# A change to a kernel

A Trainium2 kernel in Tile. Each change is traced through the code before it is run; then its result is given, and at the end why.

## The inputs

From the reference program:

~~~python
D_MODEL = 1024
BATCH = 1
SEQ = 512
DEPTH = 2
MEM_LEN = 256
GRID_W = 64
CHUNK = 128
Q_BLOCK = 128
EPS = 1e-6
GM_GROUPS = 4
GM_GROUP_DIM = 128
GM_WIDTH = GM_GROUPS * GM_GROUP_DIM
HEAD_DIM = 64
N_Q_HEADS = 8
N_KV_HEADS = 2
Q_PER_KV = N_Q_HEADS // N_KV_HEADS
ATT_WIDTH = N_Q_HEADS * HEAD_DIM
KV_WIDTH = N_KV_HEADS * HEAD_DIM
ROPE_THETA = 10000.0
MIX_WIDTH = GM_WIDTH + ATT_WIDTH
IN_WIDTH = 2 * GM_WIDTH + ATT_WIDTH + 2 * KV_WIDTH
SPLITS = (GM_WIDTH, 2 * GM_WIDTH, 2 * GM_WIDTH + ATT_WIDTH, 2 * GM_WIDTH + ATT_WIDTH + KV_WIDTH)
X_HEADS = 4
X_HEAD_DIM = D_MODEL // X_HEADS
N_EXPERTS = 16
EC_FACTOR = 2
EXPERT_FF = 1024
kernel_name = 'hybrid_gmlp_gqa_ec_encoder'
_drawn_inputs = setup_inputs
def setup_inputs(seed: int = 0) -> dict:
    key = jax.random.key(seed)
    ks = jax.random.split(key, 24)
    def nrm(k, shape, scale):
        return jax.random.normal(k, shape, jnp.float32) * scale
    def gain(k, shape):
        return 1.0 + 0.05 * jax.random.normal(k, shape, jnp.float32)
    L, D = DEPTH, D_MODEL
    return {
        'x': nrm(ks[0], (BATCH, SEQ, D), 1.0),
        'mem': nrm(ks[1], (BATCH, MEM_LEN, D), 1.0),
        'mix_norm_g': gain(ks[2], (L, D)),
        'w_in': nrm(ks[3], (L, D, IN_WIDTH), D ** -0.5),
        'gm_v_norm_g': gain(ks[4], (L, GM_WIDTH)),
        'gm_w_s': nrm(ks[5], (L, GM_GROUPS, CHUNK, CHUNK), CHUNK ** -0.5),
        'gm_b_s': gain(ks[6], (L, GM_GROUPS, CHUNK)),
        'q_norm_g': gain(ks[7], (L, HEAD_DIM)),
        'k_norm_g': gain(ks[8], (L, HEAD_DIM)),
        'branch_norm_g': gain(ks[9], (L, 2, GM_WIDTH)),
        'w_out': nrm(ks[10], (L, MIX_WIDTH, D), MIX_WIDTH ** -0.5),
        'xattn_norm_g': gain(ks[11], (L, D)),
        'mem_norm_g': gain(ks[12], (D,)),
        'xattn_w_q': nrm(ks[13], (L, D, D), D ** -0.5),
        'xattn_w_kv': nrm(ks[14], (L, D, 2 * D), D ** -0.5),
        'xattn_w_o': nrm(ks[15], (L, D, D), D ** -0.5),
        'ffn_norm_g': gain(ks[16], (L, D)),
        'w_router': nrm(ks[17], (L, D, N_EXPERTS), D ** -0.5),
        'w_gate': nrm(ks[18], (L, N_EXPERTS, D, EXPERT_FF), D ** -0.5),
        'w_up': nrm(ks[19], (L, N_EXPERTS, D, EXPERT_FF), D ** -0.5),
        'w_down': nrm(ks[20], (L, N_EXPERTS, EXPERT_FF, D), EXPERT_FF ** -0.5),
        'final_norm_g': gain(ks[21], (D,)),
    }
def setup_inputs(seed=0):
    import zlib
    import numpy as np
    out = dict(_drawn_inputs(seed))
    spreads = {}
    factors = {'xattn_norm_g': 5.971, 'mem_norm_g': 5.861, 'ffn_norm_g': 2.703}
    for name, (base, spread) in spreads.items():
        noise = np.random.default_rng([zlib.crc32(name.encode()), seed]).standard_normal(out[name].shape)
        drawn = base * np.exp(spread * noise) if base else spread * noise
        out[name] = jnp.asarray(drawn.astype(out[name].dtype))
    for name, factor in factors.items():
        out[name] = (out[name] * factor).astype(out[name].dtype)
    return out
~~~

## The kernel

This version passes the check below. Parts that the changes do not touch are left out, as marked.

~~~python
import functools
import itertools
import math
from contextlib import ExitStack
import numpy as np
import concourse.bass as bass
import concourse.mybir as mybir
F32 = mybir.dt.float32
F32R = mybir.dt.float32r
I32 = mybir.dt.int32
BF16 = mybir.dt.bfloat16
AF = mybir.ActivationFunctionType
ALU = mybir.AluOpType
AX = mybir.AxisListType
PSUM = bass.MemoryType.PSUM
P = 128
D = 1024
S = 512
L = 2
M = 256
TT = S // P
KD = D // P
NE = 16
CAP = 64
FF = 1024
NH = 8
EPS = 1e-6
def build(tc, a, out):
    nc = tc.nc
    es = ExitStack()
    ent = es.enter_context
    def pool(stack, name, bufs=1, **kw):
        return stack.enter_context(tc.tile_pool(name=name, bufs=bufs, reuse_waits="tile", **kw))
    base = pool(es, "base")
    wk = pool(es, "wk", 2)
    RD, RM = 4, 15
    kvp = pool(es, "kvp", 2, side="right")
    KV_FROM = 2
    ring, spare, loads = [None], [False], [0]
    ps = ent(tc.tile_pool(name="ps", bufs=4, space=PSUM))
    def bank(tag):
        return ps.tile([P, 512], F32, name=tag, tag=tag, bufs=4 if tag == "acc" else 2)
    turn = [0]
    def bank2():
        turn[0] ^= 1
        return bank("ms"[turn[0]])
    def slot(shape, dt, nm):
        loads[0] += 1
        if spare[0] and loads[0] % 8 == 0:
            return kvp.tile(shape, dt, name=nm, tag="k")
        return ring[0].tile(shape, dt, name=nm, tag="w")
    def load(src, b, c):
        t = slot([P, b, c], F32, "w")
        nc.sync.dma_start(t, src)
        return t
    def split_ps(p, hi, lo, col=None):
        if col is None:
            first = nc.scalar.activation(hi, p, AF.Copy)
            nc.vector.tensor_tensor(lo, p, hi.bitcast(F32), op=ALU.subtract)
        else:
            first = nc.scalar.activation(hi, p, AF.Copy, scale=col)
            nc.vector.scalar_tensor_tensor(lo, p, col, hi.bitcast(F32), op0=ALU.mult, op1=ALU.subtract)
        return first
    def mm3(o, lh, ll, rh, rl, start, stop):
        nc.tensor.matmul(o, lh, rh, start=start, stop=False)
        nc.tensor.matmul(o, lh, rl, start=False, stop=False)
        nc.tensor.matmul(o, ll, rh, start=False, stop=stop)
    def sumsq(dst, src, n):
        j = wk.tile([P, 512], BF16, name="junk", bufs=1)
        return nc.scalar.activation(j[:, 0:n], src, AF.Square, accum_out=dst)
    def rstd_from(dst, ssq, n, more=None):
        sh = list(ssq.shape)
        w = max(math.prod(sh[1:]), TT)
        if len(sh) == 2:
            v, t = (wk.tile([P, w], F32, name=nm, tag=f"{nm}{w}")[:, 0:sh[1]] for nm in ("nv", "nt"))
        else:
            v, t = (wk.tile(sh, F32, name=nm, tag=f"{nm}{w}") for nm in ("nv", "nt"))
        vec = nc.vector
        if more is None:
            vec.tensor_scalar(v, ssq, n * EPS, None, op0=ALU.add)
        else:
            vec.scalar_tensor_tensor(v, ssq, n * EPS, more, op0=ALU.add, op1=ALU.add)
        y = dst.bitcast(I32)
        vec.tensor_scalar(y, v.bitcast(I32), 1, None, op0=ALU.arith_shift_right)
        vec.tensor_scalar(y, y, -1, 0x5F3759DF, op0=ALU.mult, op1=ALU.add)
        vec.tensor_tensor(t, dst, dst, op=ALU.mult)
        vec.tensor_tensor(t, t, v, op=ALU.mult)
        vec.scalar_tensor_tensor(t, t, -10 / 3, t, op0=ALU.add, op1=ALU.mult)
        vec.scalar_tensor_tensor(dst, t, 5.0, dst, op0=ALU.add, op1=ALU.mult)
        c = 3 / 8 * n ** 0.5
        vec.scalar_tensor_tensor(t, dst, -9 / 128 * c, dst, op0=ALU.mult, op1=ALU.mult)
        vec.tensor_tensor(t, t, v, op=ALU.mult)
        return vec.scalar_tensor_tensor(dst, t, 1.5 * c, dst, op0=ALU.add, op1=ALU.mult)
    pe = [None]
    def warm(n, after):
        p = bank("acc")
        for _ in range(n):
            nosync(nc.tensor.matmul(p[:, 0:P], ident, ident, start=True, stop=True), after, "fills a wait")
    def x_stats():
        return (wk.tile([P, 2, TT], F32, name="ssq_x", tag="ssq_x"), wk.tile([P, TT], F32, name="r_x", tag="r_x"))
    def half_sumsq(ssq, t, half, src=None):
        return sumsq(ssq[:, half, t:t + 1], (x if src is None else src)[:, t, half * 512:(half + 1) * 512], 512)
    def tsl(t):
        return slice(t * P, (t + 1) * P)
    def nosync(after, before, why):
        tc.add_manual_dep(after.ins, before.ins.name,
                          mybir.DependencyInfo(mybir.DependencyClass.NoSync, mybir.DependencyReason.DATA), reason=why)
    WARM = (10, (2, 1, 1, 1, 1, 1, 1, 1), 2, 1)
    x = base.tile([P, TT, D], F32, name="x")
    xin = a["x"].rearrange("(t p) d -> p t d", p=P)
    nc.sync.dma_start(x[:, 0], xin[:, 0])
    ident = base.tile([P, P], F32, name="ident")
    nc.scalar.dma_start(ident, a["cst"][:, 0:P])
    cols = base.tile([P, 80], F32, name="cols")
    nc.scalar.dma_start(cols, a["cols"])
    rkc = base.tile([P, P + 1], F32, name="rkc")
    earlier, slots = rkc[:, 0:P], rkc[:, P:]
    wrt = base.tile([P, KD, L * NE], F32, name="wrt")
    sel = base.tile([P, L, NE], F32, name="sel")
    ones = base.tile([P, 1], F32, name="ones")
    nc.vector.memset(ones, 1.0)
    ones_b = base.tile([P, 64], BF16, name="ones_b")
    nc.vector.memset(ones_b, 1.0)
    C_MIX, C_XAT, C_FFN, C_BR, C_MEM, C_BS = 0, 16, 32, 48, 64, 72
    def col(base_, l, k):
        return cols[:, base_ + l * 8 + k:base_ + l * 8 + k + 1]
    def x_transposed(hs, t, halves=(0, 1), tag=None):
        for half in halves:
            p = bank(tag) if tag else bank2()
            for kk in range(4):
                k = half * 4 + kk
                nc.tensor.transpose(p[:, tsl(kk)], x[:, t, tsl(k)], ident)
            p3 = p.rearrange("p (k s) -> p k s", k=4)
            last = split_ps(p3, hs[half][0][:, :, tsl(t)], hs[half][1][:, :, tsl(t)])
        return last
    def aT_tiles(aTp):
        return [(aTp.tile([P, 4, S], F32R, name="ah", tag="aT"), aTp.tile([P, 4, S], F32R, name="al", tag="aT"))
                for _ in range(2)]
    def stream(wp, src, c0, width, gain=None):
        kp = 2048 // width
        n = 512 // width
        v = src.rearrange("(k p) c -> p k c", p=P)
        nk = v.shape[1]
        for k0 in range(0, nk, kp):
            wt = load(v[:, k0:k0 + kp, c0:c0 + width], kp, width)
            yield from split_w(wp, wt, k0, gain)
    def split_sb(src, hi, lo, eng):
        nc.scalar.activation(hi, src, AF.Copy)
        eng.tensor_tensor(lo, src, hi.bitcast(F32), op=ALU.subtract)
    def split_w(wp, wt, k0, gain=None, eng=None):
        kp, width = wt.shape[1], wt.shape[2]
        n = 512 // width
        for s0 in range(0, kp, n):
            hi = wp.tile([P, n, width], F32R, name="wh", tag="wh")
            lo = wp.tile([P, n, width], F32R, name="wl", tag="wl")
            for i in range(n):
                if eng is not None:
                    split_sb(wt[:, s0 + i], hi[:, i], lo[:, i], eng)
                else:
                    split_ps(wt[:, s0 + i], hi[:, i], lo[:, i],
                             None if gain is None else col(gain[0], gain[1], k0 + s0 + i))
            yield [(k0 + s0 + i, hi[:, i], lo[:, i]) for i in range(n)]
    def tok_group(wp, tag, aT, src, c0, width, evac, gain=None, post=None, mids=(), by=None, parts=None):
        mids = list(mids)
        banks = [bank(tag) if tag else bank2() for _ in range(TT)]
        nk = src.shape[0] // P
        def mm(part, t):
            for k, wh, wl in part:
                h, lo = aT[k // 4]
                mm3(banks[t][:, 0:width], h[:, k % 4, tsl(t)], lo[:, k % 4, tsl(t)], wh, wl, k == 0, k == nk - 1)
        held = []
        for part in parts or stream(wp, src, c0, width, gain):
            if post is not None and part[-1][0] >= nk - 2 * len(part):
                held += part
                if part[-1][0] < nk - 1:
# ... lines 176 to 187 left out
            if mids:
                for _ in range(-(-len(mids) // ((by or nk - 2) - part[-1][0]))):
                    mids.pop(0)()
        for t in range(TT):
            evac(t, banks[t][:, 0:width])
    mem_src = a["mem"].rearrange("(t p) d -> p t d", p=P)
    def kv_tiles():
        spare[0] = False
        return kvp.tile([P, KD, M], F32, name="KT", tag="k"), kvp.tile([P, 2, D], F32, name="V", tag="k")
    rm = base.tile([P, 2], F32, name="rm")
    def mem_stats(mem):
        ssm = wk.tile([P, 2, 2], F32, name="ssm")
        for t in range(2):
            for half in range(2):
                half_sumsq(ssm, t, half, mem)
        rstd_from(rm, ssm[:, 0], D, ssm[:, 1])
    def mem_scaled(mem, eng):
        for t in range(2):
            eng.tensor_scalar(mem[:, t], mem[:, t], rm[:, t:t + 1], None, op0=ALU.mult)
    def mem_turned(mem, mTs, k2):
        p = bank2()
        for i in range(2):
            for t in range(2):
                nc.tensor.transpose(p[:, tsl(i * 2 + t)], mem[:, t, tsl(2 * k2 + i)], ident)
        for i in range(2):
            k = 2 * k2 + i
            split_ps(p[:, i * M:(i + 1) * M], mTs[0][:, k], mTs[1][:, k], col(C_MEM, 0, k))
    def kv_stream(wp, l, q):
        return stream(wp, a["xattn_w_kv"][l], q * 512, 512)
    def k_group(wp, n, mTs, KT, parts):
        ac = [bank("acc") for _ in range(4)]
        for part in parts:
            for k, wh, wl in part:
                for c in range(4):
                    mm3(ac[c][:, 0:M], wh[:, tsl(c)], wl[:, tsl(c)], mTs[0][:, k], mTs[1][:, k], k == 0, k == KD - 1)
        for c in range(4):
            nc.scalar.copy(KT[:, n * 4 + c], ac[c][:, 0:M])
    def v_group(wp, n, mTs, V, parts):
        ac = [bank("acc") for _ in range(2)]
        for part in parts:
            for k, wh, wl in part:
                for c in range(2):
                    mm3(ac[c], mTs[0][:, k, tsl(c)], mTs[1][:, k, tsl(c)], wh, wl, k == 0, k == KD - 1)
        for c in range(2):
            nc.scalar.copy(V[:, c, n * 512:(n + 1) * 512], ac[c])
    class Final:
        def __init__(self):
            (a01, self.r), (b01, _) = x_stats(), x_stats()
            self.ssq = [a01[:, 0], a01[:, 1], b01[:, 0], b01[:, 1]]
            o = [slot([P, 2, D], F32, "o") for _ in range(2)]
            self.o = [o[t // 2][:, t % 2] for t in range(TT)]
        def load_gain(self):
            self.fg = slot([P, D], F32, "fg")
            nc.sync.dma_start(self.fg, a["fg"])
        def added(self, c0, cw, t):
            i = (0, 512, 768).index(c0)
            sumsq(self.ssq[i][:, t:t + 1], x[:, t, c0:c0 + cw], cw)
            if i == 2 and t in (0, TT - 1):
                self.scale(0 if t == 0 else 1, t + 1)
        def scale(self, t0, t1):
# ... lines 248 to 261 left out
    for l in range(L):
        dense = ExitStack()
        wps = ExitStack()
        wp = pool(wps, f"wp{l}", 3)
        aTp = pool(dense, f"aT{l}", 4)
        s2 = ExitStack()
        ring[0] = pool(s2, f"ringd{l}", RD, side="right")
        atp = pool(s2, f"atp{l}", 2)
        s1 = ExitStack()
        at = pool(s1, f"at{l}")
        hT = aT_tiles(aTp)
        ssq, rx = x_stats()
        kv_w = [load(a["w_in"][l].rearrange("(k p) c -> p k c", p=P)[:, 0:4, 1536:1792], 4, 256)]
        if l == 0:
            for t in range(1, TT):
                nc.sync.dma_start(x[:, t], xin[:, t])
        kv_w.append(load(a["w_in"][l].rearrange("(k p) c -> p k c", p=P)[:, 4:8, 1536:1792], 4, 256))
        if l == 0:
            nc.scalar.dma_start(rkc, a["cst"][:, P:])
# ... lines 281 to 286 left out
        rows = at.tile([P, 768], F32, name="rows")
        nc.sync.dma_start(rows, a["rows"][:, l])
        wsT = at.tile([P, 4, P], F32, name="wsT")
        nc.sync.dma_start(wsT, a["wsT"][:, l * 4:(l + 1) * 4])
        rp = at.tile([P, 2, 2, TT, 64], F32, name="rp")
# ... lines 292 to 300 left out
        qd = at.tile([P, TT, 8, 64], F32, name="qd", tag="qd")
        kd = at.tile([P, TT, 2, 64], F32, name="kd")
        vv = at.tile([P, TT, P], F32, name="vv")
        sq = wk.tile([P, TT, 10], F32, name="sq")
        def qk_in(src, dst, nh, i, t, ssq):
            r = rx[:, t:t + 1]
            s3 = src.rearrange("p (h d) -> p h d", h=nh)
            raw = at.tile([P, 8, 64], F32, name="raw", tag="rj", bufs=3)[:, 0:nh]
            nc.scalar.activation(raw, s3, AF.Copy, scale=r)
            j = at.tile([P, 8, 64], F32, name="rj", tag="rj", bufs=3)[:, 0:nh]
# ... lines 311 to 314 left out
            t1 = at.tile([P, 8, 64], F32, name="rt", tag="rj", bufs=3)[:, 0:nh]
# ... lines 316 to 322 left out
        def kv_evac(t, b):
            qk_in(b[:, 0:P], kd[:, t], 2, 1, t, sq[:, t, 8:10])
            nc.scalar.activation(vv[:, t], b[:, P:M], AF.Copy, scale=rx[:, t:t + 1])
        banks = [bank2() for _ in range(TT)]
        parts = [[], []]
        def kv_mm(half, t):
            if t == 0:
                for part in split_w(wp, kv_w[half], half * 4, gmix):
                    parts[half] += part
            for k, wh, wl in parts[half]:
                h, lo = hT[half]
                mm3(banks[t][:, 0:256], h[:, k % 4, tsl(t)], lo[:, k % 4, tsl(t)], wh, wl, k == 0, k == KD - 1)
        seq = [(half, t) for half in range(2) for t in range(TT)]
        for i in range(len(seq) + 2):
            if i < len(seq):
                last = x_transposed(hT, seq[i][1], (seq[i][0],), "acc")
            if i >= 2:
                kv_mm(*seq[i - 2])
        for half, t in seq:
            nosync(half_sumsq(ssq, t, half), last, "after the transposed tokens")
        rstd_from(rx, ssq[:, 0], D, ssq[:, 1])
        for t in range(TT):
            kv_evac(t, banks[t][:, 0:256])
        def pair_transposed(src, h):
            p = bank("m")
            for t in range(TT):
                nc.tensor.transpose(p[:, tsl(t)], src[:, t, h:h + 2].rearrange("p h d -> p (h d)"), ident)
            return p
        HALF = (slice(0, 64), slice(64, P))
        ks = []
        def k_scaled():
            rk = wk.tile([P, TT, 2], F32, name="rk")
            rstd_from(rk, sq[:, :, 8:10], 64)
            nc.vector.tensor_tensor(kd, kd, rk[:, :, :, None].broadcast_to([P, TT, 2, 64]), op=ALU.mult)
        kp = []
        def k_stack(i):
            if i == 0:
                kp.append(pair_transposed(kd, 0))
            p, own, other = kp[0], HALF[i], HALF[1 - i]
            kh = at.tile([P, S], F32R, name="kh", bufs=2)
            kl = at.tile([P, S], F32R, name="kl", bufs=2)
            split_ps(p[own], kh[own], kl[own])
            nc.scalar.activation(kh[other], p[own], AF.Copy)
            nc.vector.tensor_tensor(kl[other], p[own], kh[own].bitcast(F32), op=ALU.subtract)
            ks.append((kh, kl))
        def rest():
            pass
        tok_group(wp, "acc", hT, w_in, 1024, 512,
                  lambda t, b: qk_in(b, qd[:, t], 8, 0, t, sq[:, t, 0:8]), gmix, post=lambda t: None,
                  mids=[rest, k_scaled, rest, functools.partial(k_stack, 0), rest, functools.partial(k_stack, 1)])
        qsc = wk.tile([P, TT, 8], F32, name="qsc")
        rstd_from(qsc, sq[:, :, 0:8], 64)
        nqsc = wk.tile([P, TT, 8], F32, name="nqsc")
        nc.vector.tensor_scalar(nqsc, qsc, -0.125, None, op0=ALU.mult)
        nc.vector.tensor_scalar(qsc, qsc, 0.125, None, op0=ALU.mult)
        ath = atp.tile([P, 4, S], F32R, name="ath", tag="a2")
        atl = atp.tile([P, 4, S], F32R, name="atl", tag="a2")
        sqs = at.tile([P, S], F32, name="sqs")
        last_exp = [None]
        def q_stack(h):
            p = pair_transposed(qd, h)
            both = []
            for i in range(2):
                own, other = HALF[i], HALF[1 - i]
                qs = at.tile([P, S], F32R, name="qs", bufs=3)
                nc.scalar.activation(qs[own], p[own], AF.Copy)
                nc.vector.tensor_tensor(qs[other], p[own], qs[own].bitcast(F32), op=ALU.subtract)
                both.append(qs)
            return both
        def probs(h, qs, t):
            kh, kl = ks[h // 4]
            s = bank("s")
            nc.tensor.matmul(s, qs[:, tsl(t)], kh, start=True, stop=False)
            nc.tensor.matmul(s, qs[:, tsl(t)], kl, start=False, stop=True)
            m = wk.tile([P, 1], F32, name="m", bufs=4)
            nc.vector.tensor_reduce(m, s, axis=AX.X, op=ALU.max)
            nb = wk.tile([P, 1], F32, name="nb", bufs=4)
            nc.vector.tensor_tensor(nb, m, nqsc[:, t, h:h + 1], op=ALU.mult)
            pt = at.tile([P, S], F32, name="P", bufs=7)
            rs = wk.tile([P, 1], F32, name="rs", bufs=4)
            last_exp[0] = nc.scalar.activation(pt, s, AF.Exp, bias=nb, scale=qsc[:, t, h:h + 1], accum_out=rs)
            ri = wk.tile([P, 1], F32, name="ri", bufs=4)
# ... lines 405 to 407 left out
        def p_transposed(Ps, kt):
            p = bank("m")
            for t in range(TT):
                nc.tensor.transpose(p[:, tsl(t)], Ps[t][:, tsl(kt)], ident)
            o = at.tile([P, S], F32, name="PT", bufs=5)
            nc.scalar.copy(o, p)
            return o
        def pv_step(pv, hp, kt, pair):
            kvh = hp // 2
            for i in range(2):
                nc.tensor.matmul(pv[i * 64:(i + 1) * 64], vv[:, kt, kvh * 64:(kvh + 1) * 64], pair[i],
                                 start=kt == 0, stop=kt == TT - 1)
        def pv_out(pv, hp):
            if hp == 0:
                nc.scalar.activation(sqs, pv, AF.Square)
            else:
                sqt = at.tile([P, S], F32, name="sqt", tag="rj", bufs=3)
                nc.scalar.activation(sqt, pv, AF.Square)
                nc.gpsimd.tensor_tensor(sqs, sqs, sqt, op=ALU.add)
            split_ps(pv, ath[:, hp], atl[:, hp], col(C_BR, l, 4 + hp))
        even, prev, qss = [], None, q_stack(0)
        for h in range(NH + 1):
            cur, PT = [], []
            hp = (h - 1) // 2
            if h > 0 and h % 2 == 0:
                pv = bank("m")
            for t in range(TT):
                if h < NH:
                    cur.append(probs(h, qss[h], t))
                if h % 2 == 1 and t == 1 and h + 1 < NH:
                    qss += q_stack(h + 1)
                if h > 0:
                    PT.append(p_transposed(prev, t))
                    if h % 2 == 0:
                        pv_step(pv, hp, t, (even[t], PT[t]))
            if h % 2 == 0 and h > 0:
                pv_out(pv, hp)
            even, prev = PT, cur
        last_exp = last_exp[0]
        v = at.tile([P, TT, S], F32, name="v")
        u = at.tile([P, TT, S], F32, name="u", tag="qd")
        ssv = wk.tile([P, TT], F32, name="ssv")
        tok_group(wp, "acc", hT, w_in, 512, 512,
                  lambda t, b: nc.vector.tensor_scalar(v[:, t], b, rx[:, t:t + 1], None, op0=ALU.mult), gmix)
        def gelu(dst, src, **kw):
            g = nc.scalar.activation(dst, src, AF.Gelu_apprx_tanh, **kw)
            nosync(g, last_exp, "one table switch")
        for t in range(TT):
            gelu(v[:, t], v[:, t])
            sumsq(ssv[:, t:t + 1], v[:, t], 512)
        tok_group(wp, "acc", hT, w_in, 0, 512, lambda t, b: gelu(u[:, t], b, scale=rx[:, t:t + 1]), gmix)
        rv = wk.tile([P, TT], F32, name="rv")
        rstd_from(rv, ssv, 512)
# ... lines 461 to 463 left out
        r_at = wk.tile([P, TT], F32, name="r_at")
        pss = bank("m")
        for t in range(TT):
            nc.tensor.matmul(pss[:, t:t + 1], sqs[:, tsl(t)], ones, start=True, stop=True)
        rstd_from(r_at, pss[:, 0:TT], 512)
        def out_proj(tag, pair, r0, n, r, **kw):
            def evac(t, b):
                xs_ = x[:, t, n * 512:(n + 1) * 512]
                nc.vector.scalar_tensor_tensor(xs_, b, r[:, t:t + 1], xs_, op0=ALU.mult, op1=ALU.add)
            tok_group(wp, tag, [pair], a["w_out"][l][r0:r0 + 512], n * 512, 512, evac, **kw)
        ssg = wk.tile([P, TT], F32, name="ssg")
        r_gm = wk.tile([P, TT], F32, name="r_gm")
        gmh = aTp.tile([P, 4, S], F32R, name="gmh", tag="aT")
        gml = aTp.tile([P, 4, S], F32R, name="gml", tag="aT")
        for g in range(4):
            mx = bank2()
            gs = tsl(g)
            nc.tensor.matmul(mx, wsT[:, g], v[:, :, gs], start=True, stop=True)
# ... lines 482 to 484 left out
        for g in range(4):
            p = bank2()
            for t in range(TT):
                nc.tensor.transpose(p[:, tsl(t)], u[:, t, tsl(g)], ident)
            split_ps(p, gmh[:, g], gml[:, g], col(C_BR, l, g))
        for t in range(TT):
            sumsq(ssg[:, t:t + 1], u[:, t], 512)
        rstd_from(r_gm, ssg, 512)
        s1.close()
        out_proj("acc", (ath, atl), 512, 0, r_at)
        out_proj("acc", (ath, atl), 512, 1, r_at)
        if l == 0:
            mTs = [atp.tile([P, KD, M], F32R, name="mT", tag="a2") for _ in range(2)]
            mem = load(mem_src, 2, D)
            mem_stats(mem)
            mem_scaled(mem, nc.vector)
            for k2 in range(KD // 2):
                mem_turned(mem, mTs, k2)
            KT, V = kv_tiles()
        out_proj("acc", (gmh, gml), 0, 0, r_gm)
        s3 = ExitStack()
        xb = pool(s3, f"xb{l}")
        hT = [(aTp.tile([P, 4, S], F32R, name="ah", tag="aT"), aTp.tile([P, 4, S], F32R, name="al", tag="aT")),
              (xb.tile([P, 4, S], F32R, name="ah1", tag="ah1"), xb.tile([P, 4, S], F32R, name="al1", tag="al1"))]
        ssq, rx = x_stats()
        def x1_done(half):
            def f(t):
                x_transposed(hT, t, (half,))
                half_sumsq(ssq, t, half)
            return f
        out_proj("acc", (gmh, gml), 0, 1, r_gm, post=x1_done(1),
                 mids=[functools.partial(x1_done(0), t) for t in range(TT)])
        rstd_from(rx, ssq[:, 0], D, ssq[:, 1])
        xsc = wk.tile([P, TT], F32, name="xsc")
        nc.vector.tensor_scalar(xsc, rx, 1.0 / 16.0, None, op0=ALU.mult)
        nxsc = wk.tile([P, TT], F32, name="nxsc")
        nc.vector.tensor_scalar(nxsc, rx, -1.0 / 16.0, None, op0=ALU.mult)
        if l == 0:
            for n in range(2):
                k_group(wp, n, mTs, KT, kv_stream(wp, l, n))
        qh = xb.tile([P, KD, S], F32R, name="qh")
        ql = xb.tile([P, KD, S], F32R, name="ql")
        def q_group(n):
            ac = [bank("acc") for _ in range(4)]
            for part in stream(wp, a["xattn_w_q"][l], n * 512, 512, (C_XAT, l)):
                for k, wh, wl in part:
                    h, lo = hT[k // 4]
                    for c in range(4):
                        mm3(ac[c], wh[:, tsl(c)], wl[:, tsl(c)], h[:, k % 4], lo[:, k % 4], k == 0, k == KD - 1)
            for c in range(4):
                split_ps(ac[c], qh[:, n * 4 + c], ql[:, n * 4 + c])
        def scores(hp):
            Ps, kk = [], []
            for i in range(2):
                h = 2 * hp + i
                hi = xb.tile([P, 2, M], F32R, name="kh", bufs=2)
                lo = xb.tile([P, 2, M], F32R, name="kl", bufs=2)
                split_ps(KT[:, 2 * h:2 * h + 2], hi, lo)
                kk.append((hi, lo))
            for t in range(TT):
                s = bank("s")
                for i in range(2):
                    h = 2 * hp + i
                    for c in range(2):
                        mm3(s[:, i * M:(i + 1) * M], qh[:, 2 * h + c, tsl(t)], ql[:, 2 * h + c, tsl(t)],
                            kk[i][0][:, c], kk[i][1][:, c], c == 0, c == 1)
                m = wk.tile([P, 2], F32, name="m2", bufs=4)
                nc.vector.tensor_reduce(m, s.rearrange("p (i m) -> p i m", i=2), axis=AX.X, op=ALU.max)
                nb = wk.tile([P, 2], F32, name="nb2", bufs=4)
                nc.vector.tensor_scalar(nb, m, nxsc[:, t:t + 1], None, op0=ALU.mult)
                pt = xb.tile([P, 2, M], F32, name="P", bufs=8)
                rs = wk.tile([P, 2], F32, name="rs2", bufs=4)
                for i in range(2):
                    nc.scalar.activation(pt[:, i], s[:, i * M:(i + 1) * M], AF.Exp, bias=nb[:, i:i + 1],
                                         scale=xsc[:, t:t + 1], accum_out=rs[:, i:i + 1])
                ri = wk.tile([P, 2], F32, name="ri2", bufs=4)
                nc.vector.reciprocal(ri, rs)
                for i in range(2):
                    nc.vector.tensor_scalar(pt[:, i], pt[:, i], ri[:, i:i + 1], None, op0=ALU.mult)
                Ps.append(pt)
            return Ps
        q_group(0)
        P0 = scores(0)
        q_group(1)
        P1 = scores(1)
        wo0 = kvp.tile([P, 4, 512], F32, name="w", tag="k")
        w_o = a["xattn_w_o"][l]
        nc.sync.dma_start(wo0, w_o.rearrange("(k p) c -> p k c", p=P)[:, 0:4, 0:512])
        if l == 0:
            for n in range(2):
                v_group(wp, n, mTs, V, kv_stream(wp, l, 2 + n))
        oT = []
        for hp, Ps in ((0, P0), (1, P1)):
            oh = aTp.tile([P, 4, S], F32R, name="oh", tag="aT")
            ol = aTp.tile([P, 4, S], F32R, name="ol", tag="aT")
            for i in range(2):
                h = 2 * hp + i
                Vh = xb.tile([P, 2, M], F32R, name="Vh", tag="kh", bufs=2)
                Vl = xb.tile([P, 2, M], F32R, name="Vl", tag="kl", bufs=2)
                split_ps(V[:, :, h * M:(h + 1) * M], Vh, Vl)
                PT = []
                pp = xb.tile([P, 4, S], F32R, name="PT4", tag=("ah1", "al1")[i])
                for mt in range(2):
                    p = bank("m")
                    for t in range(TT):
                        nc.tensor.transpose(p[:, tsl(t)], Ps[t][:, i, tsl(mt)], ident)
                    ph, pl = pp[:, 2 * mt], pp[:, 2 * mt + 1]
                    split_ps(p, ph, pl)
                    PT.append((ph, pl))
                for c in range(2):
                    o = bank("acc")
                    for mt in range(2):
                        mm3(o, Vh[:, mt, tsl(c)], Vl[:, mt, tsl(c)], PT[mt][0], PT[mt][1], mt == 0, mt == 1)
                    split_ps(o, oh[:, 2 * i + c], ol[:, 2 * i + c])
            oT.append((oh, ol))
        s3.close()
        s2.close()
        rst = ExitStack()
        ring[0] = pool(rst, f"ringm{l}", RM, side="right")
        spare[0] = True
        def o_evac(n):
            def f(t, b):
                w = 256 if n and t == TT - 1 else 512
                for c in range(0, 512, w):
                    xs_ = x[:, t, n * 512 + c:n * 512 + c + w]
                    nc.vector.tensor_tensor(xs_, b[:, c:c + w], xs_, op=ALU.add)
            return f
        wo1 = load(w_o.rearrange("(k p) c -> p k c", p=P)[:, 4:8, 0:512], 4, 512)
        tok_group(wp, "acc", oT, w_o, 0, 512, o_evac(0),
                  parts=itertools.chain(split_w(wp, wo0, 0), split_w(wp, wo1, 4)))
        ssq, rx = x_stats()
        plg, pl = bank("s"), bank("s")
        pl = pl[:, 0:2 * TT * NE].rearrange("p (h t e) -> p h t e", h=2, t=TT)
        lgA = wk.tile([P, TT, NE], F32, name="lgA", bufs=1)
        xt2 = pool(dense, f"x2t{l}", 2)
        x2t = {}
        def x2_transposed(t, half):
            x2t[t, half] = xt2.tile([P, 4, P], F32, name="x2t")
            nq = 2 if half and t == TT - 1 else 1
            w = 4 // nq
            for q in range(nq):
                p = bank("m" if nq == 1 else "acc")
                for kk in range(w):
                    nc.tensor.transpose(p[:, tsl(kk)], x[:, t, tsl(half * 4 + q * w + kk)], ident)
                c0 = half * 512 + q * w * P
                if nq == 2:
                    dst = wk.tile([P, 1], F32, name="m", bufs=4) if q == 0 else ssq[:, 1, t:t + 1]
                    j = wk.tile([P, 512], BF16, name="junk", bufs=1)[:, 0:w * P]
                    xq = x[:, t, c0:c0 + w * P]
                    nc.vector.scalar_tensor_tensor(j, xq, 1.0, xq, op0=ALU.mult, op1=ALU.mult, accum_out=dst)
                    if q == 0:
# ... lines 636 to 641 left out
        def x2_logits(t, half):
            for kk in range(4):
                pe[0] = nc.tensor.matmul(plg[kk * 32:(kk + 1) * 32, tsl(t)], wrt[:, half * 4 + kk], x2t[t, half][:, kk],
                                         start=True, stop=True)
            if half == 1:
                lgp[t] = (xt2.tile([P, P], F32, name="lgp", bufs=1) if t < TT - 1 else
                          xt2.tile([P, 4, P], F32, name="lg3", tag="x2t")[:, 0])
                nc.scalar.copy(lgp[t], plg[:, tsl(t)])
            elif t == TT - 1:
                lgp[0] = xt2.tile([P, 4, P], F32, name="lg0", tag="x2t")
                nc.scalar.copy(lgp[0], plg.rearrange("p (t s) -> p t s", t=TT))
        def x2_summed(t, half):
            pe[0] = nc.tensor.matmul(pl[:, half, t], lgp[t] if half else lgp[0][:, t], sel[:, l], start=True, stop=True)
        def half0_summed():
            for t in range(TT):
                x2_summed(t, 0)
            nc.scalar.copy(lgA, pl[:, 0])
        def x2_done(t):
            x2_transposed(t, 1)
            if t > 1:
                x2_summed(t - 2, 1)
            if t > 0:
                x2_logits(t - 1, 1)
        mids = [(0, 0), (0, 1), (1, 0), (0, 2), (1, 1), (0, 3), (1, 2), (1, 3)]
        tok_group(wp, "acc", oT, a["xattn_w_o"][l], 512, 512, o_evac(1), post=x2_done,
                  mids=[functools.partial((x2_transposed, x2_logits)[f], t, 0) for f, t in mids] + [half0_summed])
        x2_logits(TT - 1, 1)
# ... lines 669 to 675 left out
        lg = mp.tile([P, TT, NE], F32, name="lg", tag="hs0")
        sm = wk.tile([P, TT], F32, name="sm")
        aff = mp.tile([P, TT, NE // 2, 3], F32, name="aff")
        def bc(v):
            return v[:, :, None].broadcast_to([P, TT, NE])
        last = rstd_from(rx, ssq[:, 0], D, ssq[:, 1])
        nosync(nc.vector.tensor_tensor(lg, pl[:, 1], lgA, op=ALU.add), last, "ready later")
        nc.vector.tensor_reduce(sm, lg, axis=AX.X, op=ALU.max)
        nc.vector.tensor_tensor(lg, lg, bc(sm), op=ALU.subtract)
# ... lines 685 to 692 left out
        def rank_rows(pr):
            ab = [mp.tile([P, S], F32, name="ab", tag=f"hs{e}") for e in range(2)]
            n = 2 if pr == 0 else 1
            for e in range(2):
                for h in range(n):
                    p, w = bank2(), TT // n
                    for t in range(h * w, (h + 1) * w):
                        pe[0] = nc.tensor.transpose(p[:, tsl(t - h * w)],
                                                    aff[:, t, pr, 1 + e:2 + e].broadcast_to([P, P]), ident)
                    (nc.vector.tensor_copy if h and e == 0 else nc.scalar.copy)(
                        ab[e][:, h * w * P:(h + 1) * w * P], p[:, 0:w * P])
            return ab
        last_oS, last_xg = [None], [None]
        def rank_compare(pr, e, ab):
            res = []
            for j in range(TT):
                c = mp.tile([P, S + P], BF16, name="cmp", bufs=4)
# ... lines 710 to 714 left out
                if pr == 0 and e == 0 and j < 3:
                    if j == 0:
                        tie = mp.tile([P, 3, P], BF16, name="tie", tag="xkl", bufs=2)
# ... lines 718 to 720 left out
                        nc.gpsimd.tensor_tensor(tie, tie, earlier[:, None, :].broadcast_to([P, 3, P]), op=ALU.mult)
                    res.append((c[:, 0:S], tie[:, j]))
                else:
                    nc.vector.scalar_tensor_tensor(c[:, S:], ab[e][:, tsl(j)], own, earlier,
                                                   op0=ALU.is_equal, op1=ALU.mult)
                    res.append((c[:, 0:S], c[:, S:]))
            return res
        def rank_count(pr, e, cs, fill=()):
            if e == 0:
                cnt[pr] = bank2()
            o = cnt[pr][e * 64:(e + 1) * 64]
            for j, (c, _) in enumerate(cs):
                if fill:
                    warm(fill[e * 4 + j], pe[0])
                pe[0] = nc.tensor.matmul(o, ones_b, c, start=j == 0, stop=False)
            for j, (_, c) in enumerate(cs):
                pe[0] = nc.tensor.matmul(o[:, tsl(j)], ones_b, c, start=False, stop=j == TT - 1)
            if e == 1:
                oSs[pr] = mp.tile([P, S], F32R, name="oS", bufs=2)
# ... lines 740 to 744 left out
        def wload(src, e, k0, c0, cw=512, kw=4):
            return load(src[e].rearrange("(k p) c -> p k c", p=P)[:, k0:k0 + kw, c0:c0 + cw], kw, cw)
        def first_load(src, k0, c0):
            if not xs and c0 > 0 and k0 == 6:
                t = ext.tile([P, 2, 2, 512], F32, name="w", tag="x")
            else:
                t = slot([P, 2, 2, 512], F32, "w")
            for e in range(2):
                nc.sync.dma_start(t[:, e], src[e].rearrange("(k p) c -> p k c", p=P)[:, k0:k0 + 2, c0:c0 + 512])
            return t
        rsl = mp.tile([P, 8], F32, name="rsl")
        gx = mp.tile([P, 8], F32, name="gx")
        def slot_scalars(pr, oG):
            p = bank2()
            for t in range(TT):
                nc.tensor.matmul(p[:, 0:3], oG[:, t].bitcast(F32), aff[:, t, pr], start=t == 0, stop=t == TT - 1)
            nc.vector.tensor_copy(rsl[:, pr:pr + 1], p[:, 0:1])
            for e in range(2):
                sl = slice(e * 64, (e + 1) * 64)
                nc.vector.tensor_copy(gx[sl, pr:pr + 1], p[sl, 1 + e:2 + e])
        def gather(pr, src):
            split = {}
            def split_tokens(c):
                f = slice(c * M, (c + 1) * M)
                split[c] = []
                early = pr == 0 and c == 1
                for i in range(2):
                    kw = [dict(tag=f"hT{i}"), dict(tag=f"hs{i}")] if early else [dict(bufs=2)] * 2
                    xkh = mp.tile([P, 2, M], F32R, name="xkh", **kw[0])
                    xkl = mp.tile([P, 2, M], F32R, name="xkl", **kw[1])
# ... lines 775 to 777 left out
                    if early:
                        nosync(lo, last_oS[0], "not waited for yet")
                    elif pr == 0 and c == 2:
                        nosync(hi, last_xg[0], "not waited for yet")
                    split[c].append((xkh, xkl))
            if pr == 0:
                split_tokens(0)
                split_tokens(1)
            oG = mp.tile([P, TT, P], F32R, name="oG")
            n = 2 if pr == 0 else 1
            for h in range(n):
                p, w = bank2(), TT // n
                for t in range(w):
                    pe[0] = nc.tensor.transpose(p[:, tsl(t)], oSs[pr][:, tsl(h * w + t)].bitcast(F32), ident)
                nc.scalar.copy(oG[:, h * w:(h + 1) * w], p[:, 0:w * P].rearrange("p (t s) -> p t s", t=w))
            if pr == 0:
                warm(WARM[3], pe[0])
            xT = mp.tile([P, KD, P], F32, name="xT")
            def gathered(c, between=None):
                if c not in split:
                    split_tokens(c)
                p = bank2()
                for t in range(TT):
                    xkh, xkl = split[c][t // 2]
                    nc.tensor.matmul(p[:, 0:M], oG[:, t], xkh[:, t % 2], start=t == 0, stop=False)
                    nc.tensor.matmul(p[:, 0:M], oG[:, t], xkl[:, t % 2], start=False, stop=t == TT - 1)
                    if between is not None and t == 2:
                        between()
                xg = mp.tile([P, M], F32, name="xg", **(dict(tag="cmp", bufs=4) if pr == 0 and c == 1 else {}))
                last_xg[0] = nc.scalar.copy(xg, p[:, 0:M])
                return xg
            def turned(c, xg):
                p = bank2()
                for i in range(2):
                    nc.tensor.transpose(p[:, tsl(i)], xg[:, tsl(i)], ident)
                g2 = cols[:, C_FFN + l * 8 + 2 * c:C_FFN + l * 8 + 2 * c + 2]
                nc.vector.tensor_tensor(xT[:, 2 * c:2 * c + 2], p[:, 0:M].rearrange("p (i s) -> p i s", i=2),
                                        g2[:, :, None].broadcast_to([P, 2, P]), op=ALU.mult)
            def step(c, more=None):
                xg = gathered(c)
                if more is None:
                    return turned(c, xg)
                turned(more, gathered(more, lambda: turned(c, xg)))
# ... lines 821 to 830 left out
        def planned(step, f, *args):
            plan.setdefault(divmod(step, 8), []).append(functools.partial(f, *args))
        if l + 1 < L:
            kv = {}
            def kv_start():
                kv["out"] = kv_tiles()
                kv["mT"] = [slot([P, KD, M], F32R, "mT") for _ in range(2)]
                kv["hi"], kv["lo"] = (slot([P, KD, M], F32R, "wkv") for _ in range(2))
                kv["mem"] = load(mem_src, 2, D)
            def kv_load(u):
                v = a["xattn_w_kv"][l + 1].rearrange("(k p) c -> p k c", p=P)
                kv["w"] = load(v[:, :, u * M:(u + 1) * M], KD, M)
            def kv_split(k0):
                for k in range(k0, k0 + 4, 2):
                    split_ps(kv["w"][:, k:k + 2], kv["hi"][:, k:k + 2], kv["lo"][:, k:k + 2])
            def kv_products(u):
                mh, ml = kv["mT"]
                ac = [bank("acc") for _ in range(2)]
                for k in range(KD):
                    wh, wl = kv["hi"][:, k], kv["lo"][:, k]
# ... lines 851 to 868 left out
        for pr in range(NE // 2):
# ... lines 870 to 874 left out
            def later(i, f, *args):
                todo[i].append(functools.partial(f, *args))
# ... lines 877 to 886 left out
            def between(i):
                with tc.issue_after(mm[0].ins):
                    for f in todo[i] + plan.get((pr, i), []):
                        f()
            hTs = [None, None]
            def hidden(n, ga, ua):
                hs = mp.tile([P, 512], F32, name="hs", tag=f"hs{n}")
                nc.scalar.activation(hs, ga, AF.Silu, scale=rs1)
                nc.vector.scalar_tensor_tensor(hs, ua, rs1, hs, op0=ALU.mult, op1=ALU.mult)
                return hs
            def hidden_transposed(n, hs):
                p = bank2()
                for j in range(4):
                    nc.tensor.transpose(p[:, tsl(j)], hs[:, tsl(j)], ident)
                hTs[n] = mp.tile([P, 4, P], F32, name=f"hT{n}")
                nc.vector.tensor_copy(hTs[n], p.rearrange("p (j s) -> p j s", j=4))
            def scatter(c0, cw, y):
                yh = mp.tile([P, 512], F32R, name="yh", tag="xkh", bufs=2)[:, 0:cw]
                yl = mp.tile([P, 512], F32R, name="yl", tag="xkl", bufs=2)[:, 0:cw]
                split_ps(y, yh, yl, gx[:, pr:pr + 1])
                def add():
                    for t in range(TT):
                        o = bank2()[:, 0:cw]
                        nc.tensor.matmul(o, oSs[pr][:, tsl(t)], yh, start=True, stop=False)
                        nc.tensor.matmul(o, oSs[pr][:, tsl(t)], yl, start=False, stop=True)
                        xs_ = x[:, t, c0:c0 + cw]
                        nc.vector.tensor_tensor(xs_, o, xs_, op=ALU.add)
                        if final is not None:
                            final.added(c0, cw, t)
                return add
            hss = []
            for n in range(2):
                acc = [bank("acc") for _ in range(2)]
                for k0 in (0, 4):
# ... lines 921 to 942 left out
                    if pr == 0 and n == 1 and k0 == 4:
                        for i in range(2):
                            xs.append(ext.tile([P, 2, D], F32, name="xs", tag="x"))
# ... lines 946 to 973 left out
        if l + 1 < L:
            KT, V = kv["out"]
    es.close()
_BIG = ("w_in", "w_out", "xattn_w_q", "xattn_w_kv", "xattn_w_o", "w_gate", "w_up", "w_down")
def host_arrays(inp):
# ... lines 979 to 983 left out
    def cols(v):
        return v.reshape(-1, P).T
# ... lines 986 to 997 left out
    arr["sel"] = np.ascontiguousarray(np.tile(np.eye(32, dtype=f), (4, 1)).reshape(P, L, NE))
# ... lines 999 to 1009 left out
def kernel(**inputs):
# ... lines 1011 to 1015 left out
    a = {k: nc.dram_tensor("i_" + k, v.shape, mybir.dt.from_np(v.dtype), kind="ExternalInput").ap()
         for k, v in arr.items()}
    out = nc.dram_tensor("o_x", (S, D), F32, kind="ExternalOutput").ap()
# ... lines 1019 to 1023 left out
~~~

## The check

Each version is built for the chip and then run in the instruction-level simulator with its race detector on. The run must end, and the outputs must be finite and agree with the reference within bounds. A version can fail by a data race, a semaphore race, a deadlock, NaN or inf, wrong values, a read of memory that it has not written, or a refusal by the build. The simulator fills memory that was never written with NaN and refuses most reads of bytes that still belong to an earlier tile. Tile gives a tile its slot at its first write; tiles of one tag take their slots in the order in which the code first writes them, while other ready work may be reordered; a deadlock over slots is found when the kernel is built.

## Change 1, to the kernel above

~~~diff
--- before.py
+++ after.py
@@ -64,7 +64,7 @@
     def mm3(o, lh, ll, rh, rl, start, stop):
         nc.tensor.matmul(o, lh, rh, start=start, stop=False)
         nc.tensor.matmul(o, lh, rl, start=False, stop=False)
-        nc.tensor.matmul(o, ll, rh, start=False, stop=stop)
+        return nc.tensor.matmul(o, ll, rh, start=False, stop=stop)
     def sumsq(dst, src, n):
         j = wk.tile([P, 512], BF16, name="junk", bufs=1)
         return nc.scalar.activation(j[:, 0:n], src, AF.Square, accum_out=dst)
@@ -533,7 +533,7 @@
                         mm3(ac[c], wh[:, tsl(c)], wl[:, tsl(c)], h[:, k % 4], lo[:, k % 4], k == 0, k == KD - 1)
             for c in range(4):
                 split_ps(ac[c], qh[:, n * 4 + c], ql[:, n * 4 + c])
-        def scores(hp):
+        def scores(hp, other=None):
             Ps, kk = [], []
             for i in range(2):
                 h = 2 * hp + i
@@ -542,12 +542,18 @@
                 split_ps(KT[:, 2 * h:2 * h + 2], hi, lo)
                 kk.append((hi, lo))
             for t in range(TT):
+                after = None
+                for i in range(2):
+                    if other is not None and t == (1, 2)[i]:
+                        after = other(0, i)
                 s = bank("s")
                 for i in range(2):
                     h = 2 * hp + i
                     for c in range(2):
-                        mm3(s[:, i * M:(i + 1) * M], qh[:, 2 * h + c, tsl(t)], ql[:, 2 * h + c, tsl(t)],
+                        m = mm3(s[:, i * M:(i + 1) * M], qh[:, 2 * h + c, tsl(t)], ql[:, 2 * h + c, tsl(t)],
                             kk[i][0][:, c], kk[i][1][:, c], c == 0, c == 1)
+                        if after is not None:
+                            nosync(m, after, "fills a wait")
                 m = wk.tile([P, 2], F32, name="m2", bufs=4)
                 nc.vector.tensor_reduce(m, s.rearrange("p (i m) -> p i m", i=2), axis=AX.X, op=ALU.max)
                 nb = wk.tile([P, 2], F32, name="nb2", bufs=4)
@@ -563,40 +569,51 @@
                     nc.vector.tensor_scalar(pt[:, i], pt[:, i], ri[:, i:i + 1], None, op0=ALU.mult)
                 Ps.append(pt)
             return Ps
+        def pt_split(Ps, i, pp):
+            PT = []
+            for mt in range(2):
+                p = bank2()
+                for t in range(TT):
+                    nc.tensor.transpose(p[:, tsl(t)], Ps[t][:, i, tsl(mt)], ident)
+                ph, pl = pp[:, 2 * mt], pp[:, 2 * mt + 1]
+                split_ps(p, ph, pl)
+                PT.append((ph, pl))
+            return PT
+        oT = []
+        def attended(hp, i):
+            if i == 0:
+                oT.append((aTp.tile([P, 4, S], F32R, name="oh", tag="aT"), aTp.tile([P, 4, S], F32R, name="ol", tag="aT")))
+            h = 2 * hp + i
+            Vh = xb.tile([P, 2, M], F32R, name="Vh", tag=VT[0] if l == 0 or hp else "Vh", bufs=2 if l == 0 or hp else 1)
+            Vl = xb.tile([P, 2, M], F32R, name="Vl", tag=VT[1] if l == 0 or hp else "Vl", bufs=2 if l == 0 or hp else 1)
+            split_ps(V[:, :, h * M:(h + 1) * M], Vh, Vl)
+            PT = PTs[hp, i]
+            for c in range(2):
+                o = bank("acc")
+                for mt in range(2):
+                    done = mm3(o, Vh[:, mt, tsl(c)], Vl[:, mt, tsl(c)], PT[mt][0], PT[mt][1], mt == 0, mt == 1)
+                split_ps(o, oT[hp][0][:, 2 * i + c], oT[hp][1][:, 2 * i + c])
+            return done
+        VT = ("kh", "kl")
+        PTs = {}
         q_group(0)
         P0 = scores(0)
+        if l > 0:
+            for i in range(2):
+                PTs[0, i] = pt_split(P0, i, atp.tile([P, 4, S], F32R, name="PT4", tag="a2"))
         q_group(1)
-        P1 = scores(1)
+        P1 = scores(1, attended if l > 0 else None)
         wo0 = kvp.tile([P, 4, 512], F32, name="w", tag="k")
         w_o = a["xattn_w_o"][l]
         nc.sync.dma_start(wo0, w_o.rearrange("(k p) c -> p k c", p=P)[:, 0:4, 0:512])
         if l == 0:
             for n in range(2):
                 v_group(wp, n, mTs, V, kv_stream(wp, l, 2 + n))
-        oT = []
         for hp, Ps in ((0, P0), (1, P1)):
-            oh = aTp.tile([P, 4, S], F32R, name="oh", tag="aT")
-            ol = aTp.tile([P, 4, S], F32R, name="ol", tag="aT")
             for i in range(2):
-                h = 2 * hp + i
-                Vh = xb.tile([P, 2, M], F32R, name="Vh", tag="kh", bufs=2)
-                Vl = xb.tile([P, 2, M], F32R, name="Vl", tag="kl", bufs=2)
-                split_ps(V[:, :, h * M:(h + 1) * M], Vh, Vl)
-                PT = []
-                pp = xb.tile([P, 4, S], F32R, name="PT4", tag=("ah1", "al1")[i])
-                for mt in range(2):
-                    p = bank("m")
-                    for t in range(TT):
-                        nc.tensor.transpose(p[:, tsl(t)], Ps[t][:, i, tsl(mt)], ident)
-                    ph, pl = pp[:, 2 * mt], pp[:, 2 * mt + 1]
-                    split_ps(p, ph, pl)
-                    PT.append((ph, pl))
-                for c in range(2):
-                    o = bank("acc")
-                    for mt in range(2):
-                        mm3(o, Vh[:, mt, tsl(c)], Vl[:, mt, tsl(c)], PT[mt][0], PT[mt][1], mt == 0, mt == 1)
-                    split_ps(o, oh[:, 2 * i + c], ol[:, 2 * i + c])
-            oT.append((oh, ol))
+                if (hp, i) not in PTs:
+                    PTs[hp, i] = pt_split(Ps, i, xb.tile([P, 4, S], F32R, name="PT4", tag=("ah1", "al1")[i]))
+                    attended(hp, i)
         s3.close()
         s2.close()
         rst = ExitStack()
~~~

### Trace

1. The diff, hunk by hunk.
 - `mm3` returns its third matmul.
 - `scores` gains `other`. At t=1 and t=2 it calls `other(0, 0)` and `other(0, 1)`, and orders each score `mm3` of that t behind the result. Tags touched: `s` and `acc` in PSUM.
 - New `pt_split` uses `bank2()` (tags `m`, `s`) instead of `bank("m")`.
 - New `attended` holds the old V/PT products. `oh`/`ol` stay on tag `aT`; `Vh`/`Vl` get own tags with 1 buffer when l=1 and hp=0, else `kh`/`kl`.
 - For l=1, two `PT4` tiles for hp=0 go to `atp`, tag `a2`, written between `scores(0)` and `q_group(1)`.
 - The final loop skips pairs already in `PTs`.

2. Names and coverage. `oT`, `VT`, `PTs` are bound before `q_group(0)`, so before any call of `attended`. For l=0, `other` is None and the loop runs (0,0), (0,1), (1,0), (1,1); each sets `PTs[hp, i]`, then calls `attended`. For l=1, (0,0) and (0,1) are split after `scores(0)` and consumed inside `scores(1)`. The loop then finds them in `PTs` and skips both calls, since `attended(hp, i)` sits under the same `if`. Each (hp, i) is attended once, and `oT.append` runs at i=0 for hp 0, then hp 1. `tok_group` receives `oT` with the same two pairs, and columns `2 * i + c` cover 0 to 3.

3. Does l=1 have V when `attended(0, 0)` reads it? `KT, V = kv["out"]` is set at the end of layer 0, and in layer 1 no `v_group` runs. The products that fill V are in partly omitted lines (`kv_products`), but the old code read the same V in the same layer with no writer in between. Tag `k` has 2 slots. `wo0` is written after `P1 = scores(1, ...)` and needs one slot back; KT's last reads are the splits in `scores(1)`, so KT's slot is released and V's stays. No cycle arises: nothing in `scores(1)` or `attended` waits for `wo0`.

4. `a2` slots. `atp` has 2 buffers of 8192 bytes. In layer 1 the first two are `ath`, `atl`, last read by the two `out_proj("acc", (ath, atl), ...)` calls, which come before `q_group`. `mTs` exists only for l=0, where the new `PT4` tiles are not made. So two `PT4` tiles take the two slots, each written whole: planes `2 * mt` and `2 * mt + 1` for mt 0 and 1. Their readers are in `attended(0, i)`, before `s2.close()`.

5. `aT` slots: 4. `gmh`/`gml` fill two and the new `ah`/`al` the other two. `oT[0]` needs two back: `gmh`/`gml` end with the last `out_proj`, before `x_stats` results are used. `oT[1]` needs `ah`/`al`, whose last reader is `q_group(1)`, already issued before `scores(1)`. First-write order `oh`, `ol`, then hp 1 matches the code. hp 1's `PT4` uses `ah1`/`al1`, last read by `q_group(1)`.

6. `kh`/`kl` for l=1: two tiles from `scores(0)`, two from `scores(1)`, then `Vh`/`Vl` of hp=1. Had `attended(0, ...)` used `kh` here, it would have needed slots held by `scores(1)` itself, whose matmuls are ordered behind it. The tags `Vh`/`Vl` avoid that. With 1 buffer, the second `Vh` waits for the four `mm3` calls of (0,0), which depend on no later score. Tag `P` has 8 buffers for 4 + 4 tiles, so P0 is not displaced.

7. PSUM. `attended` takes 2 `acc` banks per call of 4. `q_group(1)` held 4, evacuated by its `split_ps` calls, which do not wait on scores. `pt_split` alternates `m` and `s`; at l=1 the `s` banks it takes come after the score banks of `scores(0)`, freed by the Exp activations. Each bank is written in full (four 128-column transposes) before the split. No bank is held while waiting for something behind it.

8. Ordering edges at t=1. `nosync(m, after, ...)` puts the third matmul of each score `mm3` behind the last matmul of `attended(0, 0)`; both are on TensorE, as in `warm`. Can it close a cycle? `attended` needs V, PT4, `acc` and `aT`; none derives from the scores at t=1 or later. At t=2 `after` is reset to None, then set by `other(0, 1)`. At t=3 and t=0 there is no edge. `m` is rebound to a tile only after its last use as an instruction.

9. Are partial groups harmed? The first two matmuls of i=0, c=0 may run before the delayed third. A start for i=1 in the same bank would clear i=0's bits if it slipped ahead; the PSUM page of the Trainium skill says a `first_mm` matmul clears the whole bank over the written quadrants and that the damage is silent. Could it slip ahead? Both halves are slices of one tile `s` in one bank, and Tile tracks dependencies at bank level, keeping two TensorE instructions on a bank in queue order. All writes of `s` thus keep the written order, and i=1's start follows i=0's last matmul. `attended` writes other banks, whose starts clear nothing in `s`.

10. Operand rules. `Vh`, `PT4`, `oh` are F32R in SBUF as before; `split_ps` on V reads SBUF as before. No DMA or GpSimd access of PSUM is added.

11. Space in layer 1. `xb` was 2 × 8192 + 2 × 16384 + 4 × 2048 + 8 × 2048 = 73728 bytes; `Vh` and `Vl` add 2 × 2048 = 4096, giving 77824. Others: `base` 19104 visible, `wk` about 4672 visible, `kvp` 16384, `wp` 12288, `aTp` 32768, `atp` 16384, ring 32768, together 134368. The total is 212192, against about 208 KiB. About 800 bytes remain, and left-out lines may hold further `wk` tiles. As a comparison, the passing `at` pool sums to 76800 from printed lines in the same place, so 211168 fits already; the new peak is at most 1024 above that. The sum fits on what is printed, but a refusal stays possible.

12. Weighing. No cycle, stale slot or missing writer turned up. The riskiest new access is the early write of `oT[0]` and read of hp=0's `PT4` inside `scores(1)`, closed by the separate `Vh`/`Vl` tags and by `ath`/`atl` ending before. The main residual doubt is the narrow SBUF total, next the bank order of step 9. The forecast is a pass.

Verdict before the run: it passes the check (chance of passing: 77 in 100).

### Result

The version passed the check.

## Why change 1 passed

A near version deadlocked:

~~~text
DeadlockException: Deadlock detected!
Tile Vh_9982 (needed by I-9984, InstActivation from kernel.py::58) is waiting for a slot of tag 'kh' of pool 'xb1' (bufs=2); all of that tag's slots are held by kh_9947, kh_9951.
Tile w_10449 (needed by I-10450, InstDMACopy from kernel.py::54) is waiting for a slot of tag 'k' of pool 'kvp' (bufs=2); all of that tag's slots are held by V_4822, w_10101.
Tile wh_10239 (needed by I-10241, InstActivation from kernel.py::58) is waiting for a slot of tag 'wh' (without tag= or offset=, a tile's tag is its name) of pool 'wp1' (bufs=3); all of that tag's slots are held by wh_10191, wh_10207, wh_10223.
[cut]
~~~

From that version to this one:

~~~diff
--- before.py
+++ after.py
@@ -585,6 +585,6 @@
                 oT.append((aTp.tile([P, 4, S], F32R, name="oh", tag="aT"), aTp.tile([P, 4, S], F32R, name="ol", tag="aT")))
             h = 2 * hp + i
-            Vh = xb.tile([P, 2, M], F32R, name="Vh", tag=VT[0], bufs=2)
-            Vl = xb.tile([P, 2, M], F32R, name="Vl", tag=VT[1], bufs=2)
+            Vh = xb.tile([P, 2, M], F32R, name="Vh", tag=VT[0] if l == 0 or hp else "Vh", bufs=2 if l == 0 or hp else 1)
+            Vl = xb.tile([P, 2, M], F32R, name="Vl", tag=VT[1] if l == 0 or hp else "Vl", bufs=2 if l == 0 or hp else 1)
             split_ps(V[:, :, h * M:(h + 1) * M], Vh, Vl)
             PT = PTs[hp, i]
~~~

The riskiest place is `attended` called inside `scores(1, ...)` in layer 1. Before its t loop, `scores` fills two `kh` and two `kl` tiles of pool `xb1`, and all four t read them, so no slot of either tag is released before the t=3 products. At t=1 `after = other(0, i)` runs `attended(0, 0)`, which needs slots for `Vh` and `Vl`. `nosync(m, after, "fills a wait")` then orders the third matmul of each t=1 score `mm3` behind the last product of `attended`.

Had `Vh` used tag `kh`, it would wait for the remaining scores while they waited for it. The near version did so with `tag=VT[0], bufs=2`. Its message says `Vh_9982` waits for tag `kh` of `xb1`, "held by kh_9947, kh_9951"; likely these are the two tiles of `scores(1)`. The waits on `k` and `wh` likely follow from that.

In this version `tag=VT[0] if l == 0 or hp else "Vh"`, and its `Vl` twin, give the early calls slots of their own. At hp=1, or in layer 0, `scores(1)` is already written out, so sharing `kh`/`kl` stays safe. The rule, from the message, is that a tile waits until a slot of its tag is free.

On a chip. No chip run of this version is shown, and a pass in the simulator leaves that open.

The trace in hindsight. The forecast was right. Step 6 decided it: "would have needed slots held by `scores(1)` itself, whose matmuls are ordered behind it" is the near version's fault, and step 8 traced the added edges. The step 11 sums recount: 73728 + 4096 = 77824 for `xb`, 134368 for the rest, 212192 in all, against about 208 KiB. The pass settles the space doubt and, for this check, the bank order of step 9. Steps 3 and 11 leaned on left-out lines: the writer of V, and possible further `wk` tiles.

To carry over. When a block is moved inside a loop and that loop's later work is ordered behind it, check that the block's tiles share no tag whose slots are all held until that loop ends.
